# A change to a kernel

A Trainium2 kernel in raw Bass. Each change is traced through the code before it is run; then its result is given, and at the end why.

## The inputs

From the reference program:

~~~python
D_MODEL = 1024
BATCH = 1
SEQ = 256
DEPTH = 2
DEC_BATCH = 8
DEC_SEQ = 4
PAST_LEN = 256
PAGE_SIZE = 128
HEAD_DIM = 64
H_A = 8
H_B = 8
KV_B = 2
G_B = H_B // KV_B
H_IDX = 8
D_IDX = 64
MOBA_BLOCK = 256
MOBA_TOPK = 3
DSA_TOPK = 256
NUM_BUCKETS = 32
MAX_DISTANCE = 128
D_CONV = D_MODEL
CONV_W = 3
N_GROUPS = 4
EXPERTS_PER_GROUP = 8
N_EXPERTS = N_GROUPS * EXPERTS_PER_GROUP
EXPERT_TOPK = 2
D_EXPERT = D_MODEL // 2
EXPERT_ROWS = 128
MOBA_Q_CHUNK = 32
DSA_Q_CHUNK = 128
LN_EPS = 1e-5
N_ATTN_LAYERS = (DEPTH + 1) // 2
N_CONV_LAYERS = DEPTH // 2
ATTN_COLS = (H_A * HEAD_DIM, H_A * HEAD_DIM, H_A * HEAD_DIM,
             H_B * HEAD_DIM, KV_B * HEAD_DIM, KV_B * HEAD_DIM,
             H_IDX * D_IDX, D_IDX, H_IDX)
ATTN_SPLITS = tuple(int(s) for s in np.cumsum(ATTN_COLS)[:-1])
ATTN_IN = sum(ATTN_COLS)
ATTN_OUT = (H_A + H_B) * HEAD_DIM
kernel_name = 'hybrid_moba_dsa_shortconv_hmoe_step'
F32 = jnp.float32
~~~

The reference program's inputs, by name, type and shape:

~~~text
x_prompt: float32 [1, 256, 1024]
x_sample: float32 [8, 4, 1024]
cache_k_a: float32 [1, 20, 128, 8, 64]
cache_v_a: float32 [1, 20, 128, 8, 64]
cache_k_b: float32 [1, 20, 128, 2, 64]
cache_v_b: float32 [1, 20, 128, 2, 64]
cache_k_idx: float32 [1, 20, 128, 64]
state_conv: float32 [1, 8, 2, 1024]
page_table: int32 [8, 2]
rel_bias: float32 [32, 16]
w_attn_in: float32 [1, 1024, 2888]
w_attn_out: float32 [1, 1024, 1024]
w_conv_in: float32 [1, 1024, 3072]
conv_w: float32 [1, 3, 1024]
w_conv_out: float32 [1, 1024, 1024]
w_router_group: float32 [2, 1024, 4]
b_router_group: float32 [2, 4]
w_router_expert: float32 [2, 1024, 32]
b_router_expert: float32 [2, 32]
w_exp_gate: float32 [2, 32, 1024, 512]
w_exp_up: float32 [2, 32, 1024, 512]
w_exp_down: float32 [2, 32, 512, 1024]
ln_g: float32 [2, 2, 1024]
ln_b: float32 [2, 2, 1024]
~~~

## The kernel

This version passes the check below. Parts that the changes do not touch are left out, as marked.

~~~python
import math
from contextlib import ExitStack
import numpy as np
import concourse.bass as bass
from concourse import mybir
F32 = mybir.dt.float32
I32 = mybir.dt.int32
U32 = mybir.dt.uint32
ALU = mybir.AluOpType
ACT = mybir.ActivationFunctionType
AX = mybir.AxisListType
D = 1024
DC = D // 128
SEQ = 256
DEC_B, DEC_T = 8, 4
NS = DEC_B * DEC_T
NTOK = SEQ + NS
TILES = [(0, 128), (128, 128), (256, NS)]
STEPS = (0, 2, 1)
# ... lines 20 to 22 left out
PAST, PAGE = 256, 128
N_PAGES = PAST // PAGE
NK_S = PAST + DEC_T
HD, HA, HB, KVB, HI = 64, 8, 8, 2, 8
HEADS = HA + HB
TOPK_P = 64
TOPK_S = 65
ROUNDS_P = TOPK_P // 8
ROUNDS_S = -(-TOPK_S // 8)
PADS_S = ROUNDS_S * 8 - TOPK_S
IDX_SCALE = 1.0 / math.sqrt(64 * HI)
QK_SCALE = 1.0 / math.sqrt(HD)
# ... lines 35 to 43 left out
QA, KA, QB, KB, QI, KI, KBS = 0, 4, 8, 12, 13, 17, 18
PROJ = ([(0, 128 * c, 128, QI + c, None, None) for c in range(4)]
# ... lines 46 to 51 left out
P_KI, P_IDX, P_VA, P_KB, P_END = 5, 8, 18, 24, 27
P_MOBA = 19
PROJ_END = [sum(1 for p in PROJ if p[0] <= k) for k in range(len(W_BLOCKS))]
C_ID, C_TRI, C_ONE, C_IOTA, C_STAY = 0, 128, 256, 384, 512
# ... lines 56 to 86 left out
def build_in(nc, t, ctx):
# ... lines 88 to 104 left out
    SLOT = 3 * DC * FE
# ... lines 106 to 109 left out
    X = common(3, D)
    XT = common(DC, NTOK)
# ... lines 112 to 129 left out
    WOUT, V, KTOK = slot0(DC, D), slot0(3, 648), slot0(3, 704)
    att = region(S0 + SLOT, TOTAL)
    WIN = [att(DC, 512) for _ in range(3)]
    att_rest = region(S0 + 2 * SLOT, TOTAL)
    QKVT, BM = att_rest(19, NTOK), att_rest(17, 256)
    PB, COMB = att_rest(5, 256), att_rest(4, 256)
    YT = XT
    sample = region(S0 + SLOT, S0 + SLOT + 3 * 4096)
# ... lines 138 to 145 stand in the diff
    work = region(WORK, S0)
    PTB, SELM, ACC, RELU = work(2, 2, 128), work(2, 256), work(2, 256), work(4, 256)
    YA = RELU
    SBIAS, SMASK, PS4, SCS = work(2, NK_S), work(NK_S), work(4, NK_S), work(NK_S + PADS_S)
    AC = work(C_END - C_STAY)
    TAB, RB = work(TABLE_W), work(17)
    MX, SUM, RIN = work(32), work(32), work(32)
    SMX, SSUM, SRIN, MX8, WVT, WV, WM, PGT, PN = work(4), work(4), work(4), work(8), work(8), work(2), work(2, 32), work(16), work(4, 32)
    REP, PAT, HM, NEW, OH = (AC[:, a - C_STAY:b - C_STAY] for a, b in (
# ... lines 155 to 170 left out
    bank = [ctx.enter_context(nc.psum_tensor(f"bank{i}", [128, 512], F32)) for i in range(8)]
    SHIFTS = 16
# ... lines 173 to 178 left out
    ld_const, ld_x, ld_small, ld_rb, ld_ln, ld_pt, ld_wout = (sem("ld_" + n) for n in ("const", "x", "small", "rb", "ln", "pt", "wout"))
# ... lines 180 to 183 left out
    xT_psum, xT_evac, proj_psum, proj_evac = (sem(n) for n in ("xT_psum", "xT_evac", "proj_psum", "proj_evac"))
    ktok_psum, ktok_evac = sem("ktok_psum"), sem("ktok_evac")
    idx_psum, idx_relu, idx_acc, sel_ready, comb_ready = (sem(n) for n in ("idx_psum", "idx_relu", "idx_acc", "sel_ready", "comb_ready"))
    att_S, att_scored, att_exp, att_p, att_T, att_Tevac, att_O, att_Oevac = (
        sem("att_" + n) for n in ("S", "scored", "exp", "p", "T", "Tevac", "O", "Oevac"))
    ld_k = [sem(f"ld_k{k}") for k in range(3)]
    ld_v, ld_v_pool = sem("ld_v"), sem("ld_v_pool")
    kt_psum, kt_evac, k_new, q_zero, q_cut, smp_S, smp_Sevac, smp_relu = (
        sem(n) for n in ("kt_psum", "kt_evac", "k_new", "q_zero", "q_cut", "smp_S", "smp_Sevac", "smp_relu"))
    w_psum, w_mat, sc_psum, sc_mask, rep_psum = (sem(n) for n in ("w_psum", "w_mat", "sc_psum", "sc_mask", "rep_psum"))
    smp_scored, smp_exp, smp_p, smp_T, smp_Tevac, smp_O, smp_cut, smp_yT, smp_y = (
        sem("smp_" + n) for n in ("scored", "exp", "p", "T", "Tevac", "O", "cut", "yT", "y"))
# ... lines 196 to 210 left out
    more = [{n: sem(f"more{i}_{n}") for n in ("scat", "w", "tok", "gath", "T", "Tevac", "gu", "silu", "h", "hT", "hTe", "dn", "y", "st", "more")} for i in range(DEPTH)]
    def linker(eng, own):
        n = [0]
        def link(ins):
            n[0] += 1
            ins.then_inc(own, 1)
            eng.wait_ge(own, n[0])
        return link
    def wait(eng, s, value):
        if isinstance(value, int) and value <= 0:
            return
        eng.wait_ge(s, value)
# ... lines 223 to 228 left out
        before = sum(1 for e in range(layer * NE) if slot_of(0, e) == slot_of(layer, u))
        return 16 * (before + 2 * i + u // 3 + 1)
    def store_count(layer, e):
        return 32 * (layer * (NE // NYO) + e // NYO + 1)
    NOWHERE = 4096
    NPAIR = NE // 2
    def row_loads(layer, q):
        return 16 * (layer * (NPAIR // 2) + q // 2 + 1)
    def ygath_count(layer, j):
# ... lines 238 to 243 stand in the diff
    k_caches = [(t["cache_k_a"].rearrange(pages), 0, 512), (t["cache_k_b"].rearrange(pages), 512, 128),
                (t["cache_k_idx"].rearrange("l p t d -> (l p) t d"), 640, 64)]
    v_caches = [(t["cache_v_a"].rearrange(pages), 0, 512), (t["cache_v_b"].rearrange(pages), 512, 128)]
    n_phys = k_caches[0][0].shape[0]
    def load_batch(eng, b, caches, buf, done):
        for pg in range(N_PAGES):
            page = eng.value_load(PGT[0:1, b * N_PAGES + pg:b * N_PAGES + pg + 1].bitcast(I32), min_val=0, max_val=n_phys - 1)
            for cache, lo, n in caches:
                eng.dma_start(buf[:, pg, lo:lo + n], cache[page]).then_inc(done, 16)
# ... lines 253 to 257 left out
    def _(sp):
# ... lines 259 to 261 left out
        sp.dma_start(X[:, 0:2, :], t["x_prompt"][0].rearrange("(t p) d -> p t d", p=128)).then_inc(ld_x, 16)
        sp.dma_start(X[0:NS, 2, :], t["x_sample"].rearrange("b t d -> (b t) d")).then_inc(ld_x, 16)
        for k, (lo, n) in enumerate(W_BLOCKS):
            if k >= 3:
                sp.wait_ge(proj_psum, PROJ_END[k - 3])
            sp.dma_start(WIN[k % 3][:, :, 0:n], w_in[:, :, lo:lo + n]).then_inc(ld_win[k % 3], 16)
# ... lines 268 to 272 left out
        sp.wait_ge(proj_evac, len(PROJ))
        sp.dma_start(t["new_v_a_prompt"].rearrange(flat).rearrange(tiled, p=128), V[:, 0:2, 0:512]).then_inc(st_rows, 16)
        sp.dma_start(t["new_v_b_prompt"].rearrange(flat).rearrange(tiled, p=128), V[:, 0:2, 512:640]).then_inc(st_rows, 16)
        sp.dma_start(t["new_v_a_sample"].rearrange(flat), V[0:NS, 2, 0:512]).then_inc(st_rows, 16)
        sp.dma_start(t["new_v_b_sample"].rearrange(flat), V[0:NS, 2, 512:640]).then_inc(st_rows, 16)
        sp.wait_ge(ld_pt, 16)
        for b in range(2):
            load_batch(sp, b, k_caches, KRAW[b], ld_k[b])
            load_batch(sp, b, v_caches, VRAW[b], ld_v)
        sp.wait_ge(ktok_evac, 6)
        sp.dma_start(t["new_k_a_prompt"].rearrange(flat).rearrange(tiled, p=128), KTOK[:, 0:2, 0:512]).then_inc(st_rows, 16)
        sp.dma_start(t["new_k_b_prompt"].rearrange(flat).rearrange(tiled, p=128), KTOK[:, 0:2, 512:640]).then_inc(st_rows, 16)
        sp.dma_start(t["new_k_idx_prompt"].rearrange("l b t d -> (l b t) d").rearrange(tiled, p=128), KTOK[:, 0:2, 640:704]).then_inc(st_rows, 16)
        sp.dma_start(t["new_k_a_sample"].rearrange(flat), KTOK[0:NS, 2, 0:512]).then_inc(st_rows, 16)
        sp.dma_start(t["new_k_b_sample"].rearrange(flat), KTOK[0:NS, 2, 512:640]).then_inc(st_rows, 16)
        sp.dma_start(t["new_k_idx_sample"].rearrange("l b t d -> (l b t) d"), KTOK[0:NS, 2, 640:704]).then_inc(st_rows, 16)
# ... lines 289 to 295 stand in the diff
            load_batch(sp, b, v_caches, VRAW[b], ld_v)
        sp.wait_ge(st_rows, 160)
        def load_gate_up(layer, e):
            i, u = e // 6, e % 6
            k = slot_of(layer, u)
            if e >= 3:
# ... lines 302 to 344 left out
        def load_conv(half, parts=range(3)):
            for part in parts:
                lo = part * D + half * 512
                sp.dma_start(WC[3 * half + part], w_cv[:, :, lo:lo + 512]).then_inc(ld_wc[half], 16)
# ... lines 349 to 368 left out
        for j, i in enumerate(STEPS):
            lo, n = TILES[i]
            sp.wait_ge(ln_done, 9 + j + 1)
            out = t["y_prompt"][0, lo:lo + n] if n == 128 else t["y_sample"].rearrange("b t d -> (b t) d")
            sp.dma_start(out, X[0:n, i, :]).then_inc(st_out, 16)
        sp.wait_ge(st_out, 80)
    @block.gpsimd
    def _(pool):
        nc.gpsimd.memset(ZERO.bitcast(I32), NTOK).then_inc(zero_set, 1)
# ... lines 378 to 381 left out
        nc.gpsimd.tensor_scalar(TOKF, TOKI.bitcast(I32), float(-NOWHERE), None, ALU.add).then_inc(zero_set, 1)
# ... lines 383 to 393 left out
        pool.wait_ge(st_tab, 32)
        for a in range(128 // SHIFTS):
            rows = slice(SHIFTS * a, SHIFTS * (a + 1))
            pool.dma_start(BM[rows], skew(DIST0 - 128 - SHIFTS * a, [[pitch - 1, SHIFTS], [TABLE_W, 17], [1, 256]])).then_inc(ld_bias, 16)
        for q in range(4):
            for g in range(2):
# ... lines 400 to 407 stand in the diff
                pool.wait_ge(ld_bias, 16 * N_BIAS)
            pool.wait_ge(sel_ready, qt + 1)
# ... lines 410 to 426 stand in the diff
                pool.wait_ge(ln_stat, 3 * k + j + 1)
                nc.gpsimd.tensor_tensor(RSTD[0:n, i:i + 1], VE[0:n, i:i + 1], NEGH[0:n], ALU.pow).then_inc(ln_rstd, 1)
        def experts(layer):
            base = NE * layer
            s = more[layer]
            pool.wait_ge(ln_done, 6 * layer + 3)
# ... lines 433 to 435 left out
            for q in range(NPAIR):
                Q = NPAIR * layer + q
                pool.wait_ge(ix_ready, Q + 1)
                wait(pool, xg_T, Q - 1)
                pool.indirect_dma_start(
                    out=XROW[:, q % 2, :], out_offset=None, in_=xrows_d[layer],
                    in_offset=bass.IndirectOffsetOnAxis(ap=IDXG[:, q % 2:q % 2 + 1].bitcast(I32), axis=0),
                    bounds_check=NTOK - 1, oob_is_err=False).then_inc(xr_ld[q % 2], 16)
# ... lines 444 to 447 left out
            with pool.If(full > 0):
# ... lines 449 to 454 left out
                with pool.Fori(1, PASSES) as r:
                    with pool.Fori(0, NE) as e:
# ... lines 457 to 461 left out
                        pool.indirect_dma_start(
                            out=XG[0:CAP, :], out_offset=None, in_=xrows_d[layer],
                            in_offset=bass.IndirectOffsetOnAxis(ap=IDXC[0:CAP, 0:1].bitcast(I32), axis=0),
                            bounds_check=NTOK - 1, oob_is_err=False).then_inc(s["gath"], 16)
# ... lines 466 to 493 left out
    def _(act):
        def copy(out, in_):
            return nc.scalar.copy(out, in_)
# ... lines 497 to 500 left out
        act.dma_start(PGT[0:1, :].bitcast(I32), t["page_table"].rearrange("(o b) n -> o (b n)", o=1)).then_inc(ld_pt, 16)
        def evac_xT(k, steps=range(3)):
            for j in steps:
                lo, n = TILES[STEPS[j]]
# ... lines 505 to 508 left out
        def route(layer):
            for j, i in enumerate(STEPS):
                lo, rows = TILES[i]
                act.wait_ge(ln_done, 6 * layer + j + 1)
                act.dma_start(xrows_d[layer][lo:lo + rows], X[0:rows, i, :]).then_inc(st_x, 16)
# ... lines 514 to 521 left out
        copy(TAB[0:17, :], bank[7][0:17, 0:TABLE_W]).then_inc(tab_sb, 1)
        act.wait_ge(tab_sb, 1)
        for lo, n in ((0, 16), (16, 1)):
            act.dma_start(table_d[:, lo:lo + n, :].rearrange("p h n -> h p n"),
                          TAB[lo:lo + n, :].unsqueeze(1).to_broadcast([n, SHIFTS, TABLE_W])).then_inc(st_tab, 16)
        evac_xT(0)
        def evac_proj(g):
            _, _, n, chunk, tile, col = PROJ[g]
            act.wait_ge(proj_psum, g + 1)
            src = bank[proj_bank(g)]
            if (tile, n) == (2, 512):
                for r in range(4):
                    last = copy(V[0:NS, 2, n // 4 * r:n // 4 * (r + 1)], src[NS * r:NS * r + NS, 0:n // 4])
                last.then_inc(proj_evac, 1)
            elif chunk is None:
                rows = TILES[tile][1]
                copy(V[0:rows, tile, col:col + n], src[0:rows, 0:n]).then_inc(proj_evac, 1)
            elif chunk == KB:
                copy(QKVT[:, KB, :], src[:, 0:NTOK])
                copy(QKVT[0:64, KBS, :], src[64:128, 0:NTOK])
                copy(QKVT[64:128, KBS, :], src[0:64, 0:NTOK]).then_inc(proj_evac, 1)
            elif chunk == KI:
                copy(QKVT[0:64, KI, :], src[0:64, 0:NTOK])
                copy(QKVT[64:128, KI, :], src[0:64, 0:NTOK]).then_inc(proj_evac, 1)
            else:
                copy(QKVT[:, chunk, :], src[:, 0:NTOK]).then_inc(proj_evac, 1)
        def relu_idx(i):
            n = 128 * (i // HI + 1)
            act.wait_ge(idx_psum, i + 1)
            wait(act, idx_acc, i - 3)
            nc.scalar.activation(RELU[:, i % 4, 0:n], bank[i % 4][:, 0:n], ACT.Relu).then_inc(idx_relu, 1)
        def exps(u):
            n = 128 * (u % 2 + 1)
            act.wait_ge(att_scored, u + 1)
            nc.scalar.activation(PB[:, u % NP, 0:n], PB[:, u % NP, 0:n], ACT.Exp, bias=MX[:, u:u + 1], scale=-1.0,
                                 accum_out=SUM[:, u:u + 1]).then_inc(att_exp, 1)
# ... lines 558 to 572 stand in the diff
                relu_idx(2 * (g - P_IDX))
                relu_idx(2 * (g - P_IDX) + 1)
        act.wait_ge(idx_acc, 2 * HI)
        for u in range(AHEAD):
            exps(u)
        for k in range(P_END - P_MOBA):
# ... lines 579 to 600 stand in the diff
                nc.scalar.activation(PS4[:, j, :], PS4[:, j, :], ACT.Exp, bias=SMX[:, j:j + 1],
# ... lines 602 to 608 stand in the diff
                 bank[4 + mixer][:, 0:4 * NS].rearrange("p (c n) -> p c n", c=4)).then_inc(smp_y, 1)
        def experts(layer):
            base = NE * layer
            def store(row0, table, y, done):
                for h in range(2):
                    act.dma_start(table[bass.ds(row0, CAP), 512 * h:512 * h + 512], y[CAP * h:CAP * h + CAP]).then_inc(done, 16)
            def gathered(i, v):
# ... lines 616 to 618 left out
                wait(act, gu_psum, 2 * Q - 2)
                for half in range(2):
                    last = copy(XGT[v][:, 4 * half:4 * half + 4, :],
                                bank[half][:, 0:8 * CAP].rearrange("p (c n) -> p c n", c=4))
                last.then_inc(xg_evac, 1)
            def output(i, u):
# ... lines 625 to 627 left out
                wait(act, st_y[b], store_count(layer, e) - 32)
                copy(YO[0:2 * CAP, b, :], bank[6 + k][0:2 * CAP, :]).then_inc(y_evac, 1)
                act.wait_ge(y_evac, E + 1)
                store(e * CAP, yslot_d[layer], YO[0:2 * CAP, b, :], st_y[b])
            def step(i, u, before, nxt):
                E, k = base + number(i, u), u % 2
                act.wait_ge(gu_psum, E + 1)
                wait(act, ht_T, E - 1)
# ... lines 636 to 642 left out
            for i, (_, n) in enumerate(TILES):
                nc.scalar.activation(X[0:n, i, :], X[0:n, i, :], ACT.Copy, scale=ALPHA).then_inc(x_alpha, 1)
# ... lines 645 to 652 left out
            with act.If(full > 0):
                with act.Fori(1, PASSES) as r:
                    with act.Fori(0, NE) as e:
                        n = (r - 1) * NE + e
                        act.wait_ge(s["T"], n + 1)
                        copy(XGT[0][:, :, 0:CAP], bank[0][:, 0:DC * CAP].rearrange("p (c n) -> p c n", c=DC)).then_inc(s["Tevac"], 1)
# ... lines 659 to 662 left out
                        copy(YO[0:2 * CAP, 0, :], bank[6][0:2 * CAP, :]).then_inc(s["y"], 1)
# ... lines 664 to 673 left out
        copy(SCT, bank[7][:, 0:DC * 19].rearrange("p (c n) -> p c n", c=DC)).then_inc(cv_in, 1)
        evac_xT(2)
        for j in range(DC):
            k = j % 2
            act.wait_ge(cv_psum, 3 * j + 1)
            wait(act, cv_u, j - 1)
            copy(HSB[:, k, :], bank[3 * k][:, 0:NTOK]).then_inc(cv_h, 1)
        act.wait_ge(cv_lT, 1)
        copy(ULT[0:18, 0:512], bank[6][0:18, :])
        copy(ULT[0:18, 512:D], bank[7][0:18, :]).then_inc(cv_lsb, 1)
# ... lines 684 to 686 left out
    def _(dve):
        link = linker(dve, dve_own)
        V_ = nc.vector
        V_.memset(RB[0:33, :], 0.0).then_inc(rb_set, 1)
        dve.wait_ge(rb_set, 1)
        V_.memset(RB[32:33, :], NEG).then_inc(rb_zero, 1)
        def evac_ktok(g):
            dve.wait_ge(ktok_psum, g + 1)
# ... lines 695 to 701 stand in the diff
            acc, w = ACC[:, qt, 0:n], V[:, qt, 640 + h:641 + h]
            dve.wait_ge(idx_relu, i + 1)
            if h == 0:
                V_.tensor_scalar(acc, RELU[:, i % 4, 0:n], w, None, ALU.mult).then_inc(idx_acc, 1)
            else:
                V_.scalar_tensor_tensor(acc, RELU[:, i % 4, 0:n], w, acc, ALU.mult, ALU.add).then_inc(idx_acc, 1)
            dve.wait_ge(idx_acc, i + 1)
        dve.wait_ge(ld_bias, 16 * N_BIAS)
        def select_top(scores, rounds, rows):
            for _ in range(rounds):
                link(V_.max(MX8[0:rows, :], scores))
                link(V_.match_replace(scores, MX8[0:rows, :], scores, TAKEN))
        def select_prompt(r):
            qt = r // ROUNDS_P
            n = 128 * (qt + 1)
            acc = ACC[:, qt, 0:n]
            if r % ROUNDS_P == 0:
                link(V_.scalar_tensor_tensor(acc, acc, IDX_SCALE, BM[:, 16, 128:256] if qt == 0 else BM[:, 16, :], ALU.mult, ALU.add))
            select_top(acc, 1, 128)
            if r % ROUNDS_P == ROUNDS_P - 1:
                V_.tensor_scalar(SELM[:, qt, 0:n], acc, TAKEN / 2, NEG, ALU.is_ge, ALU.mult).then_inc(sel_ready, 1)
        def score(u):
            h, qt = u // 2, u % 2
            n = 128 * (qt + 1)
            dve.wait_ge(att_S, u + 1)
            wait(dve, att_T, u - NP + 1)
            if h < HA:
                bias = BM[:, h, 128:256] if qt == 0 else BM[:, h, :]
            else:
                dve.wait_ge(comb_ready, u - 2 * HA + 1)
                bias = COMB[:, u % 4, 0:n]
            V_.tensor_tensor_reduce(PB[:, u % NP, 0:n], bank[S_BANKS[u % NSB]][:, 0:n], bias, -QK_SCALE, 3e38,
                                    ALU.add, ALU.min, MX[:, u:u + 1]).then_inc(att_scored, 1)
        def norm(u):
            n = 128 * (u % 2 + 1)
# ... lines 737 to 775 stand in the diff
            link(V_.reciprocal(SRIN[:, j:j + 1], SSUM[:, j:j + 1]))
            link(V_.tensor_scalar(PS4[:, j, :], PS4[:, j, :], SRIN[:, j:j + 1], None, ALU.mult))
            V_.tensor_tensor(PN[:, j, :].rearrange("p (b q) -> p b q", b=DEC_B),
                             PS4[:, j, PAST:NK_S].unsqueeze(1).to_broadcast([128, DEC_B, DEC_T]),
                             NEW[:, 32 * g:32 * g + 32].rearrange("p (b q) -> p b q", b=DEC_B), ALU.mult).then_inc(smp_p, 1)
        norm_sample(0)
        norm_sample(1)
        dve.wait_ge(sc_psum, 1)
        V_.memset(SCS[0:NS, NK_S:NK_S + PADS_S], -TAKEN)
        link(V_.scalar_tensor_tensor(SCS[0:NS, 0:NK_S], bank[7][0:NS, 0:NK_S], IDX_SCALE, SMASK[0:NS, :], ALU.mult, ALU.add))
        select_top(SCS[0:NS, :], ROUNDS_S, NS)
        V_.tensor_scalar(SMASK[0:NS, :], SCS[0:NS, 0:NK_S], TAKEN / 2, NEG, ALU.is_ge, ALU.mult).then_inc(sc_mask, 1)
        mask = HM.unsqueeze(2).to_broadcast([128, 8, HD])
        for g in range(2):
            dve.wait_ge(smp_O, g + 1)
            V_.tensor_tensor(OM[:, 0, g, :].rearrange("p (h d) -> p h d", h=HA),
                             bank[4 + g][:, :].rearrange("p (h d) -> p h d", h=HA), mask, ALU.mult).then_inc(smp_cut, 1)
        dve.wait_ge(smp_Sevac, 2)
        for g in range(2):
            dve.wait_ge(rep_psum, g + 1)
            link(V_.tensor_tensor_reduce(PS4[:, 2 + g, :], bank[6 + g][:, 0:NK_S], PS4[:, 2 + g, :], QK_SCALE, -3e38,
                                         ALU.add, ALU.max, SMX[:, 2 + g:3 + g]))
            V_.tensor_scalar(SMX[:, 2 + g:3 + g], SMX[:, 2 + g:3 + g], -1.0, None, ALU.mult).then_inc(smp_scored, 1)
# ... lines 799 to 808 left out
        def norm_rows(k, j):
# ... lines 810 to 815 left out
            V_.tensor_scalar(VE[0:n, i:i + 1], MV[0:n, i, 1:2], EPS, None, ALU.add).then_inc(ln_stat, 1)
# ... lines 817 to 819 left out
            V_.scalar_tensor_tensor(x, x, RSTD[0:n, i:i + 1], LNP[0:n, 1, :], ALU.mult, ALU.add).then_inc(ln_done, 1)
# ... lines 821 to 832 left out
        def choose(layer, j):
# ... lines 834 to 842 left out
            V_.tensor_scalar(GT[0:n, 0:1], TOP8[0:n, 0:1], -1.0, None, ALU.mult).then_inc(ro_top, 1)
# ... lines 844 to 851 left out
            V_.tensor_scalar(GT[0:n, 1:2], TOP8[0:n, 0:1], -1.0, None, ALU.mult).then_inc(ro_top, 1)
# ... lines 853 to 855 left out
            V_.tensor_tensor(HOT[0:n, i, :], HOTK[0:n, 2 * i, :], HOTK[0:n, 2 * i + 1, :], ALU.add).then_inc(ro_hot, 1)
# ... lines 857 to 863 left out
        def choose_rows(layer, i, v):
            q = 3 * i + v
            Q = NE // 2 * layer + q
            if not (isinstance(q, int) and q == 0):
                dve.wait_ge(oh_ready, Q)
                V_.tensor_scalar(SLOTQ, SLOTQ, float(-2 * CAP), None, ALU.add).then_inc(oh_slot, 1)
            dve.wait_ge(oh_slot, Q + 1)
            v = q % 2
            wait(dve, ix_psum, Q - 1)
# ... lines 873 to 880 left out
        def find_rows(layer, q):
            Q = NPAIR * layer + q
            dve.wait_ge(ix_psum, Q + 1)
            wait(dve, xr_ld[q % 2], row_loads(layer, q) - 16)
            V_.tensor_scalar(IDXG[:, q % 2:q % 2 + 1].bitcast(I32), bank[q % 2][:, 0:1], float(NOWHERE), None,
                             ALU.add).then_inc(ix_ready, 1)
# ... lines 887 to 924 left out
        def experts(layer):
            base = NE * layer
            def hidden(i, u, q):
# ... lines 928 to 930 left out
                V_.tensor_tensor(h, h, bank[2 + k][CAP:2 * CAP, :], ALU.mult).then_inc(h_done, 1)
# ... lines 932 to 934 left out
                wait(dve, dn_psum, E - 1)
# ... lines 936 to 943 left out
            with dve.If(full > 0):
                with dve.Fori(1, PASSES) as r:
                    with dve.Fori(0, NE) as e:
                        n = (r - 1) * NE + e
                        dve.wait_ge(s["silu"], n + 1)
                        V_.tensor_tensor(HID[CAP:2 * CAP, 0, :], HID[CAP:2 * CAP, 0, :], bank[2][CAP:2 * CAP, :], ALU.mult).then_inc(s["h"], 1)
# ... lines 950 to 954 left out
            for j, i in enumerate(STEPS):
# ... lines 956 to 958 left out
                for k in range(2):
                    dve.wait_ge(ygath[2 * j % 4 + k], ygath_count(layer, 2 * j + k))
                    V_.scalar_tensor_tensor(x, YG[0:n, 2 * j % 4 + k, :], GATE[0:n, 2 * i + k:2 * i + k + 1], x,
                                            ALU.mult, ALU.add).then_inc(y_used, 1)
# ... lines 963 to 969 left out
        for j in range(DC):
# ... lines 971 to 978 left out
            V_.tensor_tensor(us[:, :, 2:6], HSB[:, k, SEQ:NTOK].rearrange("p (b q) -> p b q", b=DEC_B),
                             gate_c[:, SEQ:NTOK].rearrange("p (b q) -> p b q", b=DEC_B), ALU.mult).then_inc(cv_u, 1)
# ... lines 981 to 989 left out
            V_.tensor_tensor(ZT[:, j, :], CB[:, k, :], bank[3 * k + 1][:, 0:NTOK], ALU.mult).then_inc(cv_z, 1)
# ... lines 991 to 993 left out
    def _(pe):
        mm = nc.tensor.matmul
        def tr(out, in_, n):
            return nc.tensor.transpose(out, in_, ID[0:n, 0:n] if n is not None else ID[CAP:2 * CAP, CAP:2 * CAP])
        pe.wait_ge(ld_const, 32)
        pe.wait_ge(ld_rb, 16)
        mm(bank[7][0:17, 0:TABLE_W], RB[0:33, :], OH[0:33, :], start=True, stop=True).then_inc(tab_psum, 1)
        def transpose_x(k, steps=range(3)):
            for j in steps:
                i = STEPS[j]
                n = TILES[i][1]
                for half in range(2):
                    m = 6 * k + 2 * j + half
                    wait(pe, xT_evac, m - 1)
# ... lines 1008 to 1014 left out
        def project_in(g):
            load, lo, n, chunk, tile, _ = PROJ[g]
            if g == 0 or PROJ[g - 1][0] != load:
                pe.wait_ge(ld_win[load % 3], 16 * (load // 3 + 1))
            wait(pe, proj_evac, g - 3 if g < P_MOBA else g - 1)
            w = WIN[load % 3][:, :, lo:lo + n]
            out = bank[proj_bank(g)]
            for c in range(DC):
                if (tile, n) == (2, 512):
                    for r in range(4):
                        last = mm(out[NS * r:NS * r + NS, 0:n // 4], XT[:, c, SEQ:NTOK], w[:, c, n // 4 * r:n // 4 * (r + 1)],
                                  start=c == 0, stop=c == DC - 1)
                elif chunk is None:
                    tok, rows = TILES[tile]
                    last = mm(out[0:rows, 0:n], XT[:, c, tok:tok + rows], w[:, c, :], start=c == 0, stop=c == DC - 1)
                else:
                    last = mm(out[0:n, 0:NTOK], w[:, c, :], XT[:, c, :], start=c == 0, stop=c == DC - 1)
# ... lines 1032 to 1039 stand in the diff
            else:
                tr(out[0:n, 0:128], QKVT[:, KB, lo:lo + n], 128)
                last = tr(out[0:n, 128:192], QKVT[0:64, KI, lo:lo + n], 64)
            last.then_inc(ktok_psum, 1)
        def index_scores(i):
            qt, h = i // HI, i % HI
            p, n = 64 * (h % 2), 128 * (qt + 1)
            wait(pe, idx_relu, i - 3)
            mm(bank[i % 4][:, 0:n], QKVT[p:p + 64, QI + h // 2, 128 * qt:128 * qt + 128], QKVT[p:p + 64, KI, 0:n],
               start=True, stop=True).then_inc(idx_psum, 1)
        def scores(u):
            h, qt = u // 2, u % 2
            n, p = 128 * (qt + 1), 64 * (h % 2)
            if h < HA:
                q, k = QA + h // 2, KA + h // 2
            else:
                b = h - HA
                q, k = QB + b // 2, KB if b % 2 == b // (HB // KVB) else KBS
            wait(pe, att_scored, u - NSB + 1)
            mm(bank[S_BANKS[u % NSB]][:, 0:n], QKVT[p:p + 64, q, 128 * qt:128 * qt + 128], QKVT[p:p + 64, k, 0:n],
# ... lines 1060 to 1076 stand in the diff
        def unit(u):
            if u + AHEAD == 2 * HA:
                pe.wait_ge(proj_evac, P_KB)
            if u + AHEAD < 2 * HEADS:
                scores(u + AHEAD)
            transpose_p(u)
            if u >= 1:
                if u - 1 == 2 * HA:
                    pe.wait_ge(proj_evac, P_END)
                values(u - 1)
        for g in range(P_MOBA):
            project_in(g)
            if g == P_IDX:
                pe.wait_ge(proj_evac, P_KI)
            if P_IDX <= g < P_IDX + HI:
# ... lines 1092 to 1097 stand in the diff
        for k in range(P_END - P_MOBA):
# ... lines 1099 to 1112 stand in the diff
                for r in range(4):
                    last = mm(bank[4][NS * r:NS * r + NS, 0:D // 4], feat[:, c, lo:lo + NS],
                              w[:, c, D // 4 * r:D // 4 * (r + 1)], start=c == 0, stop=c == DC - 1)
            last.then_inc(op_psum, 1)
        def project(i, half, feat, w, chunks=range(DC)):
            lo, n = TILES[i]
            for c in chunks:
                rows = YA[:, c, lo:lo + n] if feat is YT and c < 4 and lo < SEQ else feat[:, c, lo:lo + n]
                last = mm(bank[2 * i + half][0:n, :], rows, w[:, c, 512 * half:512 * half + 512],
# ... lines 1122 to 1159 stand in the diff
            last = mm(bank[7][0:NS, 0:NK_S], WM[:, g, :], RIS[g], start=g == 0, stop=g == 1)
        last.then_inc(sc_psum, 1)
        def transpose_sample(j):
            pe.wait_ge(smp_p, j + 1)
            for kt in range(2):
                tr(bank[2 + j % 2][:, 128 * kt:128 * kt + 128], PS4[:, j, 128 * kt:128 * kt + 128], 128)
            tr(bank[2 + j % 2][0:NS, 256:384], PN[:, j, :], 128).then_inc(smp_T, 1)
        def values_sample(mixer, g, lo, n):
            for kt in range(3):
                for r in range(4):
                    rows = slice(32 * r, 32 * r + 32)
                    v = VRAW[4 * g + r][:, kt, lo:lo + n] if kt < 2 else V[0:NS, 2, lo:lo + n]
                    p = PT[:, 2 * mixer + g, kt, rows] if kt < 2 else PT[0:NS, 2 * mixer + g, 2, rows]
                    last = mm(bank[4 + 2 * mixer + g][rows, 0:n], p, v, start=kt == 0, stop=kt == 2)
            last.then_inc(smp_O, 1)
        def to_tokens(mixer):
            pe.wait_ge(smp_cut, 2 * mixer + 2)
            for c in range(4):
                for g in range(2):
# ... lines 1179 to 1184 stand in the diff
        for g in range(2):
            pe.wait_ge(ld_v, 16 * 2 * N_PAGES * 2 * (g + 1))
            pe.wait_ge(ld_v_pool, 16 * 2 * N_PAGES * 4)
            values_sample(0, g, 0, 512)
            if g == 0:
                pe.wait_ge(ld_wout, 16)
                project(0, 0, YT, WOUT)
        pe.wait_ge(sc_mask, 1)
        for g in range(2):
            mm(bank[6 + g][:, 0:NK_S], REP[0:NS, 128 * g:128 * g + 128], SMASK[0:NS, :], start=True, stop=True).then_inc(rep_psum, 1)
        to_tokens(0)
        project(0, 1, YT, WOUT, range(0, 4))
        for j in range(2, 4):
            transpose_sample(j)
        pe.wait_ge(smp_Tevac, 4)
        for g in range(2):
            values_sample(1, g, 512, 128)
        project(0, 1, YT, WOUT, range(4, DC))
# ... lines 1203 to 1211 left out
        def ranks(layer, j):
            pe.wait_ge(ro_hot, 3 * layer + j + 1)
            out, (_, n) = bank[RK_BANKS[j]], TILES[STEPS[j]]
            for q in range(j):
                rows = TILES[STEPS[q]][1]
                mm(out[0:n, 0:NE], ONE[0:rows, 0:n], HOT[0:rows, STEPS[q], :], start=q == 0, stop=False)
            last = mm(out[0:n, 0:NE], TRI[0:n, 0:n], HOT[0:n, STEPS[j], :], start=j == 0, stop=True)
            if j == 2:
                for q in range(3):
                    rows = TILES[STEPS[q]][1]
# ... lines 1222 to 1239 left out
        def experts(layer):
            base = NE * layer
            def chunk(x, c):
# ... lines 1243 to 1266 left out
            def gathered(q):
                Q = NPAIR * layer + q
                pe.wait_ge(xr_ld[q % 2], row_loads(layer, q))
                wait(pe, xg_evac, Q)
# ... lines 1271 to 1274 left out
            def output(i, u):
                E, k, s = base + number(i, u), u % 2, slot_of(layer, u)
                pe.wait_ge(ht_evac, E + 1)
                wait(pe, y_evac, E - 1)
                pe.wait_ge(ld_wd[s], slot_loads(layer, i, u))
                down(HT[:, k, :, :], WD[s], bank[6 + k]).then_inc(dn_psum, 1)
            def step(i, u, before):
# ... lines 1282 to 1284 left out
                wait(pe, h_done, E - 1)
# ... lines 1286 to 1387 left out
~~~

## The check

Each version is built for the chip and then run in the instruction-level simulator with its race detector on. The run must end, and the outputs must be finite and agree with the reference within bounds. A version can fail by a data race, a semaphore race, a deadlock, NaN or inf, wrong values, a read of memory that it has not written, or a refusal by the build. The simulator fills memory that was never written with NaN and refuses most reads of bytes that still belong to an earlier tile.

## Change 1, to the kernel above

~~~diff
--- before.py
+++ after.py
@@ -138,8 +138,8 @@
     KRAW = [sample(N_PAGES, 704) for _ in range(2)]
     KTB = [sample(6, NK_S) for _ in range(2)]
     over_bm = region(S0 + 2 * SLOT + 19 * NTOK, TOTAL)
-    VRAW = [sample(N_PAGES, 640) for _ in range(2)] + [over_bm(N_PAGES, 640) for _ in range(4)] + [a[:, :, 0:640] for a in KRAW]
     KRAW.append(over_bm(N_PAGES, 704))
+    VRAW = [sample(N_PAGES, 640) for _ in range(2)] + [over_bm(N_PAGES, 640) for _ in range(4)] + [a[:, :, 0:640] for a in KRAW[0:2]]
     OM = region(S0 + SLOT + 2 * N_PAGES * 704, S0 + 2 * SLOT)(2, 2, 512)
     QAS, QBS, QIS, PT = sample(4, DEC_B, 32), sample(DEC_B, 32), sample(DEC_B, 32), sample(4, 3, 128)
     RIS = [sample(NK_S) for _ in range(2)]
@@ -238,6 +238,11 @@
         return 16 * (layer * (2 if j % 4 < 2 else 1) + j // 4 + 1)
     AHEAD, NP, NSB = 2, 5, 2
     S_BANKS = (0, 1)
+    def t_bank(u):
+        return 2 + u % 2 if u < 2 * HA else 2
+    def o_bank(u):
+        return 4 + (u // 4) % 2 if u < 2 * HA else 3
+    KEY_BANK = 7
     def proj_bank(g):
         return 4 + g % 4 if g < P_MOBA else 6 + g % 2
     pages = "l p t h d -> (l p) t (h d)"
@@ -289,7 +294,7 @@
         for b in range(2, DEC_B):
             wait(sp, kt_psum, 3 * (b - 2))
             if b == 2:
-                sp.wait_ge(att_Oevac, HEADS // 2)
+                sp.wait_ge(att_scored, 2 * HA)
             load_batch(sp, b, k_caches, KRAW[b % 3], ld_k[b % 3])
         for b in range(6, DEC_B):
             sp.wait_ge(kt_psum, 3 * (b + 1))
@@ -400,8 +405,7 @@
                 pool.dma_start(SBIAS[32 * q:32 * q + 32, g, :],
                                skew(DIST0 - PAST + 8 * g * TABLE_W, [[TABLE_W, 8], [pitch - 1, 4], [1, NK_S]])).then_inc(ld_bias, 16)
         pool.dma_start(SMASK[0:NS, :], skew(DIST0 - PAST + 16 * TABLE_W, [[0, 8], [pitch - 1, 4], [1, NK_S]])).then_inc(ld_bias, 16)
-        pool.wait_ge(proj_evac, len(PROJ))
-        for u in range(2 * HB):
+        def combine_mask(u):
             h, qt = HA + u // 2, u % 2
             n = 128 * (qt + 1)
             if u == 0:
@@ -410,17 +414,24 @@
             wait(pool, att_scored, 2 * HA + u - 3)
             nc.gpsimd.tensor_tensor(COMB[:, u % 4, 0:n], BM[:, h, 256 - n:256] if qt == 0 else BM[:, h, 0:n],
                                     SELM[:, qt, 0:n], ALU.add).then_inc(comb_ready, 1)
-        for b in range(DEC_B):
+        def new_keys(b):
             lo = SEQ + DEC_T * b
             wait(pool, smp_S, b - 1)
             nc.gpsimd.tensor_copy(KTB[b % 2][:, 0:4, PAST:NK_S], QKVT[:, KA:KA + 4, lo:lo + DEC_T])
             nc.gpsimd.tensor_copy(KTB[b % 2][:, 4, PAST:NK_S], QKVT[:, KB, lo:lo + DEC_T])
             nc.gpsimd.tensor_copy(KTB[b % 2][0:64, 5, PAST:NK_S], QKVT[0:64, KI, lo:lo + DEC_T]).then_inc(k_new, 1)
-            if b == 1:
-                pool.wait_ge(ld_pt, 16)
-                pool.wait_ge(att_Oevac, HEADS // 2)
-                for v in range(2, 6):
-                    load_batch(pool, v, v_caches, VRAW[v], ld_v_pool)
+        for u in range(4):
+            combine_mask(u)
+        pool.wait_ge(proj_evac, P_END)
+        for b in range(DEC_B):
+            new_keys(b)
+            for u in (4 + 2 * b, 5 + 2 * b):
+                if u < 2 * HB:
+                    combine_mask(u)
+        pool.wait_ge(ld_pt, 16)
+        pool.wait_ge(att_Oevac, HEADS // 2)
+        for v in range(2, 6):
+            load_batch(pool, v, v_caches, VRAW[v], ld_v_pool)
         def rstd(k):
             for j, i in enumerate(STEPS):
                 n = TILES[i][1]
@@ -558,15 +569,17 @@
         def evac_T(u):
             act.wait_ge(att_T, u + 1)
             wait(act, att_O, u - 1)
-            copy(PTB[:, u % 2, 0:u % 2 + 1, :], bank[2 + u % 2][:, 0:128 * (u % 2 + 1)].rearrange("p (a b) -> p a b", b=128)).then_inc(att_Tevac, 1)
+            copy(PTB[:, u % 2, 0:u % 2 + 1, :], bank[t_bank(u)][:, 0:128 * (u % 2 + 1)].rearrange("p (a b) -> p a b", b=128)).then_inc(att_Tevac, 1)
+        def evac_O(c):
+            act.wait_ge(att_O, 4 * c + 4)
+            y = YA[:, c, :] if c < HA // 2 else YT[:, c, 0:SEQ]
+            copy(y, bank[o_bank(4 * c)][:, 0:SEQ]).then_inc(att_Oevac, 1)
         def unit(u):
             evac_T(u)
             if u + AHEAD < 2 * HEADS:
                 exps(u + AHEAD)
-            if u % 4 == 3:
-                act.wait_ge(att_O, u + 1)
-                y = YA[:, u // 4, :] if u < 2 * HA else YT[:, u // 4, 0:SEQ]
-                copy(y, bank[4 + (u // 4) % 2][:, 0:SEQ]).then_inc(att_Oevac, 1)
+            if u % 4 == 0 and u > 0:
+                evac_O(u // 4 - 1)
         for g in range(P_MOBA):
             evac_proj(g)
             if P_IDX <= g < P_IDX + HI:
@@ -579,22 +592,28 @@
             evac_proj(P_MOBA + k)
             unit(2 * k)
             unit(2 * k + 1)
-        for u in range(2 * HA, 2 * HEADS):
-            unit(u)
+        def evac_keys(b, j):
+            wait(act, smp_S, b - 1)
+            act.wait_ge(kt_psum, 3 * b + j + 1)
+            src = bank[KEY_BANK][:, :].rearrange("p (a b) -> p a b", b=128)
+            if j < 2:
+                copy(KTB[b % 2][:, 0:4, 128 * j:128 * j + 128], src).then_inc(kt_evac, 1)
+            else:
+                copy(KTB[b % 2][:, 4, 0:PAST], src[:, 0:2, :])
+                copy(KTB[b % 2][0:64, 5, 0:PAST], src[0:64, 2:4, :]).then_inc(kt_evac, 1)
+        def relu_sample(g):
+            act.wait_ge(smp_S, 4 * g + 4)
+            nc.scalar.activation(RIS[g], bank[6][:, 0:NK_S], ACT.Relu).then_inc(smp_relu, 1)
         for b in range(DEC_B):
-            wait(act, smp_S, b - 1)
-            for j in range(3):
-                g = 3 * b + j
-                act.wait_ge(kt_psum, g + 1)
-                src = bank[g % 4][:, :].rearrange("p (a b) -> p a b", b=128)
-                if j < 2:
-                    copy(KTB[b % 2][:, 0:4, 128 * j:128 * j + 128], src).then_inc(kt_evac, 1)
-                else:
-                    copy(KTB[b % 2][:, 4, 0:PAST], src[:, 0:2, :])
-                    copy(KTB[b % 2][0:64, 5, 0:PAST], src[0:64, 2:4, :]).then_inc(kt_evac, 1)
-            if b % 4 == 3:
-                act.wait_ge(smp_S, b + 1)
-                nc.scalar.activation(RIS[b // 4], bank[6][:, 0:NK_S], ACT.Relu).then_inc(smp_relu, 1)
+            unit(2 * HA + 2 * b)
+            evac_keys(b, 0)
+            unit(2 * HA + 2 * b + 1)
+            evac_keys(b, 1)
+            if b == 4:
+                relu_sample(0)
+            evac_keys(b, 2)
+        evac_O(HEADS // 2 - 1)
+        relu_sample(1)
         for js in ((0, 1), (2, 3)):
             for j in js:
                 act.wait_ge(smp_scored, j + 1)
@@ -602,7 +621,8 @@
                                      accum_out=SSUM[:, j:j + 1]).then_inc(smp_exp, 1)
             for j in js:
                 act.wait_ge(smp_T, j + 1)
-                copy(PT[:, j, :, :], bank[2 + j % 2][:, 0:384].rearrange("p (a b) -> p a b", b=128)).then_inc(smp_Tevac, 1)
+                copy(PT[:, j, 0:2, :], bank[2 + j % 2][:, 0:256].rearrange("p (a b) -> p a b", b=128))
+                copy(PT[0:NS, j, 2, :], bank[2 + j % 2][0:NS, 256:384]).then_inc(smp_Tevac, 1)
         for mixer in range(2):
             act.wait_ge(smp_yT, mixer + 1)
             copy(YT[:, 4 * mixer:4 * mixer + 4, SEQ:NTOK],
@@ -695,7 +715,7 @@
             i, part = g // 2, g % 2
             n = TILES[i][1]
             lo, cols = (0, 512) if part == 0 else (512, 192)
-            V_.tensor_copy(KTOK[0:n, i, lo:lo + cols], bank[6 + g % 2][0:n, 0:cols]).then_inc(ktok_evac, 1)
+            V_.tensor_copy(KTOK[0:n, i, lo:lo + cols], bank[4 + g % 3][0:n, 0:cols]).then_inc(ktok_evac, 1)
         for i in range(2 * HI):
             qt, h = i // HI, i % HI
             n = 128 * (qt + 1)
@@ -737,39 +757,49 @@
             dve.wait_ge(att_exp, u + 1)
             link(V_.reciprocal(RIN[:, u:u + 1], SUM[:, u:u + 1]))
             V_.tensor_scalar(PB[:, u % NP, 0:n], PB[:, u % NP, 0:n], RIN[:, u:u + 1], None, ALU.mult).then_inc(att_p, 1)
+        def weigh_heads():
+            dve.wait_ge(w_psum, 1)
+            for g in range(2):
+                link(V_.tensor_tensor(WVT, bank[3][:, 8 * g:8 * g + 8], HM, ALU.mult))
+                link(V_.tensor_reduce(WV[:, g:g + 1], WVT, AX.X, ALU.add))
+                V_.tensor_scalar(WM[:, g, :], PAT[:, 32 * g:32 * g + 32], WV[:, g:g + 1], None, ALU.mult).then_inc(w_mat, 1)
+        def cut_queries():
+            dve.wait_ge(proj_evac, P_END)
+            V_.memset(QAS, 0.0)
+            V_.memset(QBS, 0.0).then_inc(q_zero, 1)
+            dve.wait_ge(q_zero, 1)
+            for h in range(HA):
+                p, c = 64 * (h % 2), h // 2
+                kv = 64 * (h // (HB // KVB))
+                def cut(lo, chunk):
+                    return QKVT[lo:lo + 64, chunk, SEQ:NTOK].rearrange("p (b q) -> p b q", b=DEC_B)
+                V_.tensor_copy(QAS[p:p + 64, c, :, 4 * h:4 * h + 4], cut(p, QA + c))
+                V_.tensor_copy(QBS[kv:kv + 64, :, 4 * h:4 * h + 4], cut(p, QB + c))
+                last = V_.tensor_copy(QIS[0:64, :, 4 * h:4 * h + 4], cut(p, QI + c))
+            last.then_inc(q_cut, 1)
+        def bias_sample(g):
+            dve.wait_ge(smp_S, 4 * g + 4)
+            link(V_.tensor_tensor_reduce(PS4[:, g, :], bank[4][:, 0:NK_S], SBIAS[:, 0, :], QK_SCALE, -3e38,
+                                         ALU.add, ALU.max, SMX[:, g:g + 1]))
+            V_.tensor_scalar(SMX[:, g:g + 1], SMX[:, g:g + 1], -1.0, None, ALU.mult).then_inc(smp_scored, 1)
+            V_.tensor_tensor(PS4[:, 2 + g, :], bank[5][:, 0:NK_S], SBIAS[:, 1, :], ALU.add).then_inc(smp_Sevac, 1)
         for r in range(2 * ROUNDS_P):
             select_prompt(r)
+        weigh_heads()
         for u in range(AHEAD):
             score(u)
         for u in range(2 * HEADS):
             norm(u)
             if u + AHEAD < 2 * HEADS:
                 score(u + AHEAD)
-            if u % 2 == 1 and u > 2 * HA and (u - 2 * HA) // 2 < 6:
-                evac_ktok((u - 2 * HA) // 2)
-        V_.memset(QAS, 0.0)
-        V_.memset(QBS, 0.0).then_inc(q_zero, 1)
-        dve.wait_ge(q_zero, 1)
-        for h in range(HA):
-            p, c = 64 * (h % 2), h // 2
-            kv = 64 * (h // (HB // KVB))
-            def cut(lo, chunk):
-                return QKVT[lo:lo + 64, chunk, SEQ:NTOK].rearrange("p (b q) -> p b q", b=DEC_B)
-            V_.tensor_copy(QAS[p:p + 64, c, :, 4 * h:4 * h + 4], cut(p, QA + c))
-            V_.tensor_copy(QBS[kv:kv + 64, :, 4 * h:4 * h + 4], cut(p, QB + c))
-            last = V_.tensor_copy(QIS[0:64, :, 4 * h:4 * h + 4], cut(p, QI + c))
-        last.then_inc(q_cut, 1)
-        dve.wait_ge(w_psum, 1)
-        for g in range(2):
-            link(V_.tensor_tensor(WVT, bank[7][:, 8 * g:8 * g + 8], HM, ALU.mult))
-            link(V_.tensor_reduce(WV[:, g:g + 1], WVT, AX.X, ALU.add))
-            V_.tensor_scalar(WM[:, g, :], PAT[:, 32 * g:32 * g + 32], WV[:, g:g + 1], None, ALU.mult).then_inc(w_mat, 1)
-        for g in range(2):
-            dve.wait_ge(smp_S, 4 * g + 4)
-            link(V_.tensor_tensor_reduce(PS4[:, g, :], bank[4][:, 0:NK_S], SBIAS[:, 0, :], QK_SCALE, -3e38,
-                                         ALU.add, ALU.max, SMX[:, g:g + 1]))
-            V_.tensor_scalar(SMX[:, g:g + 1], SMX[:, g:g + 1], -1.0, None, ALU.mult).then_inc(smp_scored, 1)
-            V_.tensor_tensor(PS4[:, 2 + g, :], bank[5][:, 0:NK_S], SBIAS[:, 1, :], ALU.add).then_inc(smp_Sevac, 1)
+            if u == 2 * HA - 1:
+                cut_queries()
+            if 2 * HA <= u < 2 * HA + 2:
+                for g in range(3):
+                    evac_ktok(3 * (u - 2 * HA) + g)
+            if u == 2 * HA + 9:
+                bias_sample(0)
+        bias_sample(1)
         def norm_sample(j):
             g = j % 2
             dve.wait_ge(smp_exp, j + 1)
@@ -1032,8 +1062,8 @@
             last.then_inc(proj_psum, 1)
         def keys_to_tokens(g):
             (lo, n), part = TILES[g // 2], g % 2
-            wait(pe, ktok_evac, g - 1)
-            out = bank[6 + g % 2]
+            wait(pe, ktok_evac, g - 2)
+            out = bank[4 + g % 3]
             if part == 0:
                 for c in range(4):
                     last = tr(out[0:n, 128 * c:128 * c + 128], QKVT[:, KA + c, lo:lo + n], 128)
@@ -1060,17 +1090,17 @@
                start=True, stop=True).then_inc(att_S, 1)
         def transpose_p(u):
             pe.wait_ge(att_p, u + 1)
-            wait(pe, att_Tevac, u - 1)
+            wait(pe, att_Tevac, u - 1 if u < 2 * HA else u)
             for kt in range(u % 2 + 1):
-                last = tr(bank[2 + u % 2][:, 128 * kt:128 * kt + 128], PB[:, u % NP, 128 * kt:128 * kt + 128], 128)
+                last = tr(bank[t_bank(u)][:, 128 * kt:128 * kt + 128], PB[:, u % NP, 128 * kt:128 * kt + 128], 128)
             last.then_inc(att_T, 1)
         def values(u):
             h, qt = u // 2, u % 2
             pe.wait_ge(att_Tevac, u + 1)
             if u % 4 == 0:
-                wait(pe, att_Oevac, u // 4 - 1)
+                wait(pe, att_Oevac, u // 4 - 1 if u <= 2 * HA else u // 4)
             col = 64 * h if h < HA else 512 + 64 * ((h - HA) // (HB // KVB))
-            out = bank[4 + (h // 2) % 2][64 * (h % 2):64 * (h % 2) + 64, 128 * qt:128 * qt + 128]
+            out = bank[o_bank(u)][64 * (h % 2):64 * (h % 2) + 64, 128 * qt:128 * qt + 128]
             for kt in range(qt + 1):
                 last = mm(out, V[:, kt, col:col + 64], PTB[:, u % 2, kt, :], start=kt == 0, stop=kt == qt)
             last.then_inc(att_O, 1)
@@ -1092,6 +1122,9 @@
                 index_scores(2 * (g - P_IDX))
                 index_scores(2 * (g - P_IDX) + 1)
         pe.wait_ge(idx_relu, 2 * HI)
+        for g in range(2):
+            last = mm(bank[3][:, 8 * g:8 * g + 8], REP[0:NS, 128 * g:128 * g + 128], V[0:NS, 2, 640:648], start=True, stop=True)
+        last.then_inc(w_psum, 1)
         pe.wait_ge(proj_evac, P_VA - 2)
         for u in range(AHEAD):
             scores(u)
@@ -1099,14 +1132,53 @@
             project_in(P_MOBA + k)
             if k == 0:
                 pe.wait_ge(proj_evac, P_VA)
+                pe.wait_ge(w_mat, 2)
             unit(2 * k)
             unit(2 * k + 1)
+        def transpose_keys(b, j):
+            pe.wait_ge(ld_k[b % 3], 16 * 3 * N_PAGES * (b // 3 + 1))
+            wait(pe, kt_evac, 3 * b + j)
+            out = bank[KEY_BANK]
+            if j < 2:
+                for c in range(4):
+                    last = tr(out[:, 128 * c:128 * c + 128], KRAW[b % 3][:, j, 128 * c:128 * c + 128], 128)
+            else:
+                for pg in range(N_PAGES):
+                    tr(out[:, 128 * pg:128 * pg + 128], KRAW[b % 3][:, pg, 512:640], 128)
+                    last = tr(out[0:64, 256 + 128 * pg:384 + 128 * pg], KRAW[b % 3][:, pg, 640:704], 128)
+            last.then_inc(kt_psum, 1)
+        def scores_sample(b):
+            pe.wait_ge(kt_evac, 3 * b + 3)
+            pe.wait_ge(k_new, b + 1)
+            if b == 0:
+                pe.wait_ge(q_cut, 1)
+                pe.wait_ge(ktok_evac, 6)
+            if b == 4:
+                pe.wait_ge(smp_Sevac, 1)
+                pe.wait_ge(smp_relu, 1)
+            rows = slice(32 * (b % 4), 32 * (b % 4) + 32)
+            for c in range(4):
+                mm(bank[4][rows, 0:NK_S], QAS[:, c, b, :], KTB[b % 2][:, c, :], start=c == 0, stop=c == 3)
+            mm(bank[5][rows, 0:NK_S], QBS[:, b, :], KTB[b % 2][:, 4, :], start=True, stop=True)
+            mm(bank[6][rows, 0:NK_S], QIS[0:64, b, :], KTB[b % 2][0:64, 5, :], start=True, stop=True).then_inc(smp_S, 1)
         pe.wait_ge(proj_evac, P_END)
-        for u in range(2 * HA, 2 * HEADS):
-            unit(u)
-            if u % 2 == 1 and (u - 2 * HA) // 2 < 6:
-                keys_to_tokens((u - 2 * HA) // 2)
+        for b in range(DEC_B):
+            unit(2 * HA + 2 * b)
+            if b == 0:
+                pe.wait_ge(att_Oevac, HA // 2)
+                for g in range(3):
+                    keys_to_tokens(g)
+            transpose_keys(b, 0)
+            unit(2 * HA + 2 * b + 1)
+            if b == 0:
+                for g in range(3, 6):
+                    keys_to_tokens(g)
+            transpose_keys(b, 1)
+            if b > 0:
+                scores_sample(b - 1)
+            transpose_keys(b, 2)
         values(2 * HEADS - 1)
+        scores_sample(DEC_B - 1)
         def project_small(feat, w):
             lo = TILES[2][0]
             for c in range(DC):
@@ -1122,38 +1194,7 @@
                           start=c == 0, stop=c == DC - 1)
             if half == 1 and chunks[-1] == DC - 1:
                 last.then_inc(op_psum, 1)
-        pe.wait_ge(att_Oevac, HEADS // 2)
-        for g in range(2):
-            last = mm(bank[7][:, 8 * g:8 * g + 8], REP[0:NS, 128 * g:128 * g + 128], V[0:NS, 2, 640:648], start=True, stop=True)
-        last.then_inc(w_psum, 1)
-        pe.wait_ge(q_cut, 1)
-        def transpose_keys(b):
-            pe.wait_ge(ld_k[b % 3], 16 * 3 * N_PAGES * (b // 3 + 1))
-            for j in range(3):
-                g = 3 * b + j
-                wait(pe, kt_evac, g - 3)
-                if j < 2:
-                    for c in range(4):
-                        last = tr(bank[g % 4][:, 128 * c:128 * c + 128], KRAW[b % 3][:, j, 128 * c:128 * c + 128], 128)
-                else:
-                    for pg in range(N_PAGES):
-                        tr(bank[g % 4][:, 128 * pg:128 * pg + 128], KRAW[b % 3][:, pg, 512:640], 128)
-                        last = tr(bank[g % 4][0:64, 256 + 128 * pg:384 + 128 * pg], KRAW[b % 3][:, pg, 640:704], 128)
-                last.then_inc(kt_psum, 1)
-        transpose_keys(0)
-        for b in range(DEC_B):
-            if b + 1 < DEC_B:
-                transpose_keys(b + 1)
-            pe.wait_ge(kt_evac, 3 * b + 3)
-            pe.wait_ge(k_new, b + 1)
-            if b == 4:
-                pe.wait_ge(smp_Sevac, 1)
-                pe.wait_ge(smp_relu, 1)
-            rows = slice(32 * (b % 4), 32 * (b % 4) + 32)
-            for c in range(4):
-                mm(bank[4][rows, 0:NK_S], QAS[:, c, b, :], KTB[b % 2][:, c, :], start=c == 0, stop=c == 3)
-            mm(bank[5][rows, 0:NK_S], QBS[:, b, :], KTB[b % 2][:, 4, :], start=True, stop=True)
-            mm(bank[6][rows, 0:NK_S], QIS[0:64, b, :], KTB[b % 2][0:64, 5, :], start=True, stop=True).then_inc(smp_S, 1)
+        pe.wait_ge(kt_evac, 3 * DEC_B)
         pe.wait_ge(smp_relu, 2)
         pe.wait_ge(w_mat, 2)
         for g in range(2):
@@ -1179,6 +1220,7 @@
                     last = mm(bank[4 + mixer][:, NS * c:NS * c + NS], OM[:, mixer, g, 128 * c:128 * c + 128],
                               PAT[:, 32 * g:32 * g + 32], start=g == 0, stop=g == 1)
             last.then_inc(smp_yT, 1)
+        pe.wait_ge(att_Oevac, HEADS // 2)
         for j in range(2):
             transpose_sample(j)
         pe.wait_ge(smp_Tevac, 2)
~~~

### Trace

1. Hunks in order.
- a. `KRAW[2]` is allocated first in `over_bm`, before `VRAW[2..5]`.
- b. New `t_bank`, `o_bank` and `KEY_BANK = 7`.
- c. SP: the `KRAW[2]` load waits `att_scored >= 16` in place of `att_Oevac >= 8`.
- d, e. Pool: `combine_mask` is interleaved with `new_keys`; the V loads move to the end.
- f, g. ACT: `evac_O` is delayed; `evac_keys` (bank 7) and `relu_sample` are interleaved with units 16..31.
- h. The PT copy is split.
- i. `evac_ktok` reads banks 4..6.
- j. DVE: `weigh_heads` (bank 3), `cut_queries` and `bias_sample` move earlier.
- k, l. PE: `keys_to_tokens`, `transpose_p`, `values` change banks and waits.
- m to p. PE: the weight matmul goes to bank 3; sample work is interleaved; waits on `kt_evac` 24 and `att_Oevac` 8 are added.

2. Hunks a and c. `over_bm` starts at `S0 + 2*SLOT + 19*NTOK`, where `BM` starts after `QKVT`. `KRAW[2]` takes 2*704 = 1408 words, BM rows 0..5 (5.5 rows of 256). Does anything still read them? Those are heads h < 8, read by `score(u)` for u < 16, which `sp.wait_ge(att_scored, 2 * HA)` covers. Pool reads rows 8..15 and `select_prompt` row 16. The region's total is unchanged. Closed.

3. Deadlock over `KRAW[2]`? SP first waits `ktok_evac >= 6`. DVE gives that at u = 16, 17, after PE's `keys_to_tokens(0..5)` in b = 0. PE needs `ld_k[2]` only at b = 2. `keys_to_tokens(3)` waits `ktok_evac >= 1`, given after `norm(16)` and `score(18)`. `score(18)` needs `att_S >= 19` (PE unit 16) and `comb_ready >= 3` (first four masks). All available.

4. Pool interleave. `combine_mask(4)` waits `att_scored >= 17`. `new_keys(2)` waits `smp_S >= 1`, from `scores_sample(0)` in PE b = 1, after unit 19. Unit 19 needs `att_p >= 20`; DVE runs `score(20)` before `norm(19)`, needing `comb_ready >= 5`, mask 4, issued after `new_keys(0)`. Middle trip: `new_keys(5)` waits `smp_S >= 4` (PE b = 4, unit 25, `score(26)`, mask 10, issued after `new_keys(3)`). `new_keys(7)` needs `scores_sample(5)`; all masks are done by then. No cycle.

5. `scores_sample(4)` in PE b = 5 waits `smp_Sevac >= 1` and `smp_relu >= 1`. `bias_sample(0)` at u = 25 waits `smp_S >= 4`, given in PE b = 4 after unit 25, which needs `norm(25)`, issued earlier on DVE. `relu_sample(0)` in ACT b = 4 follows `evac_keys(4,1)`, whose `kt_psum >= 14` comes before `scores_sample(3)`. Both are met.

6. Bank 7. `transpose_keys(b,j)` waits `kt_evac >= 3b+j`; ACT waits `kt_psum >= 3b+j+1`. The last projection g = 26 uses bank 6, g = 25 bank 7; `pe.wait_ge(proj_evac, P_END)` precedes both reuses. The later write of `sc_psum` is guarded by `kt_evac >= 24`. The SP wait `kt_psum >= 3*(b-2)` for b = 3 is 3, all reads of `KRAW[0]`. Closed.

7. `evac_O` delayed. ACT unit 4 waits `att_O >= 4`, from `values(3)` in PE unit 4. `values(16)` runs in unit 17, waits `att_Oevac >= 3`, and writes bank 3. `values(20)` waits 5, `evac_O(4)` in ACT unit 20, which needs `values(19)` from PE unit 20. PE's wait for 4 in b = 0 follows unit 16, which issues `values(15)`. `evac_O(4)` writes `YT` = `XT` after all projections. No cycle and no overlap.

8. Banks 2 and 3. `transpose_p(16)` waits `att_Tevac >= 16`, so bank 3 was evacuated by `evac_T(15)` before `values(16)`. The weight matmul into bank 3 follows `idx_relu >= 16`. It reads `V[0:NS, 2, 640:648]`; the PROJ entry that writes it is left out. `transpose_p(1)` follows `w_mat >= 2`. DVE reaches `weigh_heads` after `select_prompt`, which depends on nothing later in PE's stream. The two `start=True` matmuls are complete groups on disjoint columns; the Trainium skill, "PSUM — Partial Sum Buffer", says the first flag clears bits, not data.

9. Banks 4..6. `keys_to_tokens(0..2)` follow `att_Oevac >= 4`; g = 3 waits `ktok_evac >= 1` for bank 4, g = 5 waits 3 for bank 6. `scores_sample(0)` waits `ktok_evac >= 6`. Ordered.

10. Aliases of `WIN`. `WIN[0..2]` occupy `S0+SLOT` plus 3*4096 words, as does `sample`. Offsets: `KRAW[0:2]` 0..2816, `KTB` 2816..5936, `VRAW[0:2]` 5936..8496, `QAS` from 8496 (`WIN[2]`). `cut_queries` waits `proj_evac >= 27`, as does Pool before `new_keys(0)`. ACT's `evac_keys` follows `kt_psum`, after PE's wait on 27. `RIS` is later. `att_rest` starts at `S0+2*SLOT`; `FE` is left out.

11. Aliases in `work`. `YA = RELU` is unchanged. `PS4` has its own words. `PB` and `COMB` lie under `VRAW[2..5]`: `over_bm` spans 1408+5120 = 6528 words, against BM 4352, PB 1280, COMB 1024. The loads wait `att_Oevac >= 8`, after all 32 units. Closed.

12. `cut_queries` on DVE. `memset(QAS)` carries no increment, only `memset(QBS)`; this pattern is moved unchanged, and the DVE queue is strict FIFO. `QIS[0:64]` is written for all 32 columns by h = 0..7.

13. `bias_sample(0)` increments `smp_scored` early. ACT waits on it only after its loop: j = 0 needs 1, j = 1 needs 2 from `bias_sample(1)`. Counts keep their meaning. `bias_sample(0)` reads banks 4 and 5 while ACT reads bank 6, and PE writes banks 0..3 and 7. No shared bank.

14. Pool's `new_keys(b)` and ACT's `evac_keys` write `KTB[b%2]` in disjoint columns after `smp_S >= b-1`. For b = 2 that is 1, the read by `scores_sample(0)`. ACT `evac_keys(2,0)` sits after unit 20 and PE gave `smp_S` = 1 in b = 1. For b = 7 the wait is 6, from `scores_sample(5)` in PE b = 6. Matching slots.

15. Removed waits. Pool's `proj_evac` wait before the masks is gone; the masks read `BM` and `SELM` under `ld_bias` and `sel_ready`, and write `COMB`. Does `COMB` overlap live `WIN`? `QKVT` starts lower and is written during projections, so the region is clear of `WIN`. Pool reads `BM` row 8+ while `KRAW[2]` writes rows 0..5: disjoint. The DMA that wrote `BM` is ordered through DVE's `ld_bias` wait.

16. After the loop. PE writes bank 7 after `smp_relu >= 2`. `transpose_sample(1)` into bank 3 waits `att_Oevac >= 8`; bank 2 was evacuated before `values(31)`. Hunk h reads only the written rows 0:32 of columns 256:384, and `values_sample` reads `PT[0:NS, ., 2]`. `VRAW[6..7]` loads wait `kt_psum` 21 and 24, the last reads of `KRAW[0]` and `KRAW[1]`. `values_sample` into bank 4 follows `smp_Tevac >= 2`, downstream of `bias_sample(1)`. Bank 5: `smp_p` comes from `norm_sample`, after the bank 5 read on DVE.

17. PE waits `w_mat >= 2` before unit 0 but after `scores(0..1)`; ACT's `exps(0)` precedes `evac_proj(19)` and needs `score(0)`, after `weigh_heads`. `pe.wait_ge(proj_evac, P_VA)` needs only 18. No cycle.

18. Weighing. No fault was traced to a failure. The riskiest new accesses are the `KRAW[2]` load over `BM` rows 0..5, closed by `sp.wait_ge(att_scored, 2 * HA)`, and the earlier read of `V[0:NS, 2, 640:648]`, whose producer index is not printed; `idx_acc` uses the same columns for tiles 0 and 1 before it. The version is expected to pass; a data race is the likeliest alternative.

Verdict before the run: it passes the check (chance of passing: 70 in 100).

### Result

The version passed the check. It also gave the right result on a Trainium2 chip.

## Why change 1 passed

A near version read memory that it had not written, or went out of bounds:

~~~text
RuntimeError: Attempt to read data for psum tensor bank2 (id: 3) accessed memory that's partially uninitialized
~~~

From that version to this one:

~~~diff
--- before.py
+++ after.py
@@ -622,5 +622,6 @@
             for j in js:
                 act.wait_ge(smp_T, j + 1)
-                copy(PT[:, j, :, :], bank[2 + j % 2][:, 0:384].rearrange("p (a b) -> p a b", b=128)).then_inc(smp_Tevac, 1)
+                copy(PT[:, j, 0:2, :], bank[2 + j % 2][:, 0:256].rearrange("p (a b) -> p a b", b=128))
+                copy(PT[0:NS, j, 2, :], bank[2 + j % 2][0:NS, 256:384]).then_inc(smp_Tevac, 1)
         for mixer in range(2):
             act.wait_ge(smp_yT, mixer + 1)
~~~

The place most exposed was the evacuation of the sample transposes. `transpose_sample` writes columns 0:256 of `bank[2 + j % 2]` on all 128 partitions, but its last transpose writes only `[0:NS, 256:384]`, 32 partitions. The old copy read `[:, 0:384]` on all 128.

Before the change, the sample keys were transposed into `bank[g % 4]`, filling all 512 columns of banks 2 and 3 (g = 6 and g = 3, for instance). That likely protected the old copy. The change moves these transposes to `KEY_BANK = 7`. In the printed code before that point, `index_scores` and `transpose_p` reach at most column 256 of bank 2, so partitions 32..127 of columns 256:384 stay unwritten.

The near version kept the wide copy, and the message names `bank2` as partially uninitialized; j = 0 reads bank 2 first. The rule comes from the message: the simulator refuses a copy out of PSUM that covers unwritten bytes, even if no later instruction uses them. The line that keeps this version right is `copy(PT[0:NS, j, 2, :], bank[2 + j % 2][0:NS, 256:384])`. The code shows nothing is lost, since `values_sample` reads only `PT[0:NS, 2 * mixer + g, 2, rows]`. For the same reason the wide copy would likely have done no harm on a chip (not run).

The trace in hindsight. Step 16 decided it: the split copy "reads only the written rows 0:32 of columns 256:384". It did not link this to the key transposes leaving banks 0..3, and step 18 ranked other accesses as riskier.

Step 10 holds in "`RIS` is later": `relu_sample(0)` now writes `RIS[0]` at b = 4, earlier than before the change, but still after `evac_keys` and so after PE's wait on `proj_evac >= 27`.

Steps 8, 10 and 15 rested on left-out lines (`PROJ`, `FE`). Step 12 closed `memset(QAS)` on queue order and unchanged code. The simulator pass settles the doubts over `V[0:NS, 2, 640:648]`, the `WIN` aliases and `KRAW[2]` over `BM` for the check.

To carry over. When a change moves matmuls or transposes to other PSUM banks, list for each bank they leave the later reads, and check that every partition and column read still has a writer. A copy wider than the transpose before it may have relied on the moved writes.
